# A change to a kernel

A Trainium2 kernel in raw Bass. Each change is traced through the code before it is run; then its result is given, and at the end why.

## The inputs

From the reference program:

~~~python
D_MODEL = 1024
BATCH = 1
SEQ = 1024
DEPTH = 1
DEC_BATCH = 1
DEC_SEQ = 64
PAST_LEN = 256
CHUNK = 64
MIX_WIDTH = D_MODEL
RWKV_WIDTH = MIX_WIDTH // 2
RWKV_HEAD = 64
RWKV_HEADS = RWKV_WIDTH // RWKV_HEAD
DECAY_LORA = 32
AAA_LORA = 32
GATE_LORA = 64
GLA_WIDTH = MIX_WIDTH - RWKV_WIDTH
GLA_HEADS = 4
GLA_DV = GLA_WIDTH // GLA_HEADS
GLA_DK = GLA_DV // 2
GLA_KEY_WIDTH = GLA_HEADS * GLA_DK
GLA_GATE_RANK = 16
GLA_TAU = 16.0
RWKV_PROJ = 3 * RWKV_WIDTH + DECAY_LORA + AAA_LORA + GATE_LORA
GLA_PROJ = 2 * GLA_KEY_WIDTH + GLA_WIDTH + GLA_GATE_RANK + GLA_WIDTH
IN_PROJ = RWKV_PROJ + GLA_PROJ
N_GROUPS = 4
EXPERTS_PER_GROUP = 4
N_EXPERTS = N_GROUPS * EXPERTS_PER_GROUP
TOP_K = 2
D_EXPERT = 512
RMS_EPS = 1e-6
LNX_EPS = 64e-5
kernel_name = "rwkv7_gla_hier_moe_streaming_step"
~~~

The reference program's inputs, by name, type and shape:

~~~text
x_prompt: float32 [1, 1024, 1024]
x_sample: float32 [1, 64, 1024]
c_prompt: float32 [1, 1024]
c_sample: float32 [1, 1024]
state_rwkv_shift: float32 [1, 1, 1664]
state_rwkv_wkv: float32 [1, 1, 8, 64, 64]
state_gla_kv: float32 [1, 1, 4, 64, 128]
w_ada: float32 [1, 1024, 6144]
b_ada: float32 [1, 6144]
norm1_g: float32 [1, 1024]
norm2_g: float32 [1, 1024]
w_in: float32 [1, 1024, 3216]
mu_shift: float32 [1, 1664]
w0: float32 [1, 512]
w_decay_up: float32 [1, 32, 512]
a0: float32 [1, 512]
w_a_up: float32 [1, 32, 512]
w_g_up: float32 [1, 64, 512]
k_k: float32 [1, 512]
k_a: float32 [1, 512]
r_k: float32 [1, 8, 64]
lnx_w: float32 [1, 512]
lnx_b: float32 [1, 512]
w_gla_gate_up: float32 [1, 16, 256]
b_gla_gate: float32 [1, 256]
gla_norm_g: float32 [1, 512]
w_out: float32 [1, 1024, 1024]
w_router_group: float32 [1, 1024, 4]
b_router_group: float32 [1, 4]
w_router_expert: float32 [1, 1024, 16]
b_router_expert: float32 [1, 16]
w_expert_gate: float32 [1, 16, 1024, 512]
w_expert_up: float32 [1, 16, 1024, 512]
w_expert_down: float32 [1, 16, 512, 1024]
w_ada_final: float32 [1024, 2048]
b_ada_final: float32 [2048]
normf_g: float32 [1024]
~~~

## The kernel

This version passes the check below. Parts that the changes do not touch are left out, as marked.

~~~python
from contextlib import ExitStack
import concourse.bass as bass
from concourse import mybir
F32 = mybir.dt.float32
I32 = mybir.dt.int32
U32 = mybir.dt.uint32
ALU = mybir.AluOpType
ACT = mybir.ActivationFunctionType
AX_X = mybir.AxisListType.X
P = 128
D = 1024
KT = D // P
SEQ = 1024
DEC = 64
T = SEQ + DEC
NP = SEQ // P
NT = NP + 1
# ... lines 18 to 22 left out
NE, NG, EG = 16, 4, 4
DE = 512
S_MAIN, S_OVER = P, 64
TAILS = [64, 48, 48, 32, 32, 32, 16, 16, 16] + [0] * (NE - 9)
S_MAX = S_MAIN + 64
def tail_of(p):
    return TAILS[p]
def tail_places():
    at, places = 0, []
# ... lines 32 to 37 left out
TAIL_AT = tail_places()
T_TAIL = NE
CAP = T + S_OVER
TAIL_ROWS = max(TAIL_AT[p] + TAILS[p] for p in range(NE))
T_OVER = NE + -(-TAIL_ROWS // P)
NBO = max((2 * T - sum(S_MAIN + tail_of(p) for p in range(k)) + k * (S_OVER - 1)) // S_OVER for k in range(2, NE + 1))
# ... lines 44 to 59 left out
def build(nc, a, o, debug=None):
    ctx = ExitStack()
    with ctx:
# ... lines 63 to 66 left out
        def dram(name, shape, dt=F32):
            return nc.dram_tensor(name, shape, dt, kind="Internal").ap()
        d = {
# ... lines 70 to 73 left out
            "xs": dram("expert_inputs", (NE * CAP, D)),
# ... lines 75 to 80 left out
            "after": sb("after", [P, P]),
# ... lines 82 to 99 left out
            "earlier": sb("earlier", [P, 4, 4]),
# ... lines 101 to 135 left out
        then(V.tensor_tensor(beats[:, :, :], ahead[:, :, :], c["earlier"][:, :, :], ALU.is_gt))
        then(V.tensor_reduce(out=out, in_=beats[:, :, :], axis=AX_X, op=ALU.add))
# ... lines 138 to 147 left out
    then(V.tensor_reduce(out=le, in_=tmp16[:, :, :].rearrange("p g e -> p e g"), axis=AX_X, op=ALU.add))
# ... lines 149 to 157 left out
    then(V.tensor_reduce(out=c["row_f"][:, :], in_=c["slot32"][:, :, :], axis=AX_X, op=ALU.add))
# ... lines 159 to 161 left out
def need(eng, sem, value):
    if not isinstance(value, int) or value > 0:
        eng.wait_ge(sem, value)
def reg(eng, value):
    return value if isinstance(value, int) else eng.to_reg(value)
def modulation_block(nc, a, d, c, psum):
    with nc.cleanup_on_exit(), ExitStack() as ctx:
# ... lines 169 to 220 left out
        xs = a["x_sample"].rearrange("a t d -> (a t) d")
# ... lines 222 to 230 left out
        def _(sp):
            sp.dma_start(cs[0:1, :], a["c_prompt"]).then_inc(c_loaded, 16)
            sp.dma_start(cs[1:2, :], a["c_sample"]).then_inc(c_loaded, 16)
            def x_tiles(which):
                for n in which:
                    sp.dma_start(xin[0:rows_of(n), n, :], xp[n * P:(n + 1) * P, :] if n < NP else xs).then_inc(x_loaded[n], 16)
# ... lines 237 to 252 left out
        def _(pool):
# ... lines 254 to 270 left out
            for p_ in range(NE):
                for i, v in enumerate((S_MAIN + TAILS[p_], T_TAIL * P - S_MAIN + TAIL_AT[p_])):
# ... lines 273 to 276 left out
            nc.gpsimd.iota(first_row_i[:, :], [[CAP, NE]], base=0, channel_multiplier=0).then_inc(route_consts, 1)
            pool.wait_ge(route_consts, 2)
            nc.gpsimd.tensor_scalar(c["earlier"][:, :, :], earlier_i[:, :, :], 0.0, -1e-37, ALU.is_gt, ALU.mult).then_inc(route_consts, 1)
# ... lines 280 to 408 left out
def projection_block(nc, a, d, c, banks):
    with nc.cleanup_on_exit(), ExitStack() as ctx:
        sems = {}
        def sg(name):
            if name not in sems:
                sems[name] = nc.alloc_semaphore(name=name)
            return sems[name]
# ... lines 416 to 439 left out
        CHUNKS = ((0, 352), (352, 704), (704, T))
# ... lines 441 to 455 left out
        def gla_done(eng, name):
            slot, use, _ = GLA[name]
            eng.wait_ge(sg(slot + "_done"), use)
# ... lines 459 to 463 left out
        def of_bank(first, i, rows=P):
            three = banks[0:rows, 512 * first:512 * first + 1536].rearrange("p (c t) -> p c t", c=3)
# ... lines 466 to 472 left out
        def col(name, j):
            return par[:, bass.ds(PC[name] + j, 1)]
        @block.sync
        def _(sp):
            def w_load(n, at, m=P):
                sp.dma_start(W[n][:, :, 0:m], w_in[:, :, bass.ds(at, m)]).then_inc(sg("w_loaded_" + n), 16)
# ... lines 479 to 482 left out
            def mod_load(j, u):
                w_, b_, at, _ = mod_piece(j, u)
                need(sp, sg("ada_done"), 3 * j + u)
                sp.dma_start(w_mod[:, :, :], w_[:, :, bass.ds(at, 512)]).then_inc(sg("ada_loaded"), 16)
                need(sp, sg("ada_added"), 3 * j + u)
                for r in range(4):
                    sp.dma_start(b_mod[32 * r:32 * r + 32, :], b_[:, bass.ds(at + P * r, P)].to_broadcast([32, P])).then_inc(sg("ada_loaded"), 16)
            def up_load(j):
                need(sp, sg("g_done"), j)
                for lo, hi, name in ((0, 32, "w_decay_up"), (32, 64, "w_a_up"), (64, 128, "w_g_up")):
                    sp.dma_start(up[lo:hi, :], a[name][0][:, bass.ds(j * P, P)]).then_inc(sg("up_loaded"), 16)
# ... lines 494 to 528 left out
            def fetch(lo, hi):
                first = feat.rearrange("(f p) t -> p f t", p=P)[:, lo:hi, 0:P]
                sp.dma_start(c["feats0"][:, lo:hi, :], first).then_inc(sg("first_fetched"), 16)
# ... lines 532 to 552 left out
        def _(pool):
# ... lines 554 to 560 left out
            def store(n, row, src, ready):
                need(pool, sg("made_" + n), ready)
                pool.dma_start(feat[bass.ds(row * P, P), :], src[:, :]).then_inc(sg("stored_" + n), 16)
            def mod_store(j, u):
                *_, at = mod_piece(j, u)
                need(pool, sg("ada_added"), 3 * j + u + 1)
                for r in range(4):
                    pool.dma_start(d["mod"][:, bass.ds(at + P * r, P)], mod[32 * r:32 * r + 2, :]).then_inc(sg("ada_stored"), 16)
            def features(j):
# ... lines 570 to 577 left out
                pool.dma_start(feat[bass.ds((F_V + j) * P, P), :], mix["v"][:, :]).then_inc(sg("stored_V"), 16)
# ... lines 579 to 593 left out
        def out_of(first, i, rows=P):
            lo, hi = CHUNKS[i]
            return banks[0:rows, 512 * (first + i):512 * (first + i) + hi - lo]
        @block.tensor
        def _(pe):
            def project(dst, w):
                for i, (lo, hi) in enumerate(CHUNKS):
                    for q in range(KT):
                        mm = pe.matmul(out_of(dst, i), w[:, q, :], hT[:, q, lo:hi], start=q == 0, stop=q == KT - 1)
                return mm
            def raise_rank(dst, lo_row, hi_row, src):
                for i, (lo, hi) in enumerate(CHUNKS):
                    mm = pe.matmul(out_of(dst, i), up[lo_row:hi_row, :], src[lo_row:hi_row, lo:hi], start=True, stop=True)
                return mm
            def head_sums(dst, src):
                for i, (lo, hi) in enumerate(CHUNKS):
                    mm = pe.matmul(out_of(dst, i), c["headones"][:, :], src[:, lo:hi], start=True, stop=True)
# ... lines 611 to 621 left out
            for i, (lo, hi) in enumerate(CHUNKS):
                for q in range(KT):
                    if i == 0:
                        pe.wait_ge(sg(("h_even", "h_odd")[q % 2]), q // 2 * 2 + 2)
                    mm = pe.matmul(out_of(B, i), W["v"][:, q, :], hT[:, q, lo:hi], start=q == 0, stop=q == KT - 1)
# ... lines 627 to 664 left out
            def gate_rank(p):
                pe.wait_ge(sg("dg_made"), 1)
                pe.wait_ge(sg("gate_up_loaded"), 128)
                for i, (lo, hi) in enumerate(CHUNKS):
                    mm = pe.matmul(out_of(B, i), gate_up[:, p, :], dg[:, lo:hi], start=True, stop=True)
# ... lines 670 to 673 left out
            for i, (lo, hi) in enumerate(CHUNKS):
                for s in range(2):
                    for r in range(4):
                        mm = pe.matmul(banks[32 * r:32 * r + 32, 512 * (A + i):512 * (A + i) + hi - lo], W["k"][:, 2 * r + s, 0:32],
                                       hT[:, 2 * r + s, lo:hi], start=s == 0, stop=s == 1)
# ... lines 679 to 697 left out
        def _(act):
# ... lines 699 to 708 left out
            def take(n, src, done, index):
                need(act, sg(n + "_mixed"), done * 2)
                unpack(n, src, sg(n + "_read"))
                nc.scalar.copy(raw[n][:, SEQ + 1:SEQ + 2], sh[:, index]).then_inc(sg(n + "_before"), 1)
# ... lines 713 to 722 left out
            def features(j):
                act.wait_ge(sg("k_done"), j + 1)
                take("k", A, j, bass.ds(4 + j, 1))
# ... lines 726 to 729 left out
                take("r", B, j, bass.ds(j, 1))
# ... lines 731 to 746 left out
                nc.scalar.activation(c["decay_mid"][:, bass.ds(j, 1), :].rearrange("p a n -> p (a n)"), mid[:, :], ACT.Exp).then_inc(sg("mid_made"), 1)
                act.wait_ge(sg("v_done"), j + 2)
                take("v", A, j, bass.ds(8 + j, 1))
# ... lines 750 to 765 left out
            def decays(p):
# ... lines 767 to 781 left out
                nc.scalar.activation(c["gla_mid"][:, bass.ds(p, 1), :].rearrange("p a n -> p (a n)"), mid[:, :], ACT.Exp).then_inc(sg("mid_made"), 1)
            def out_gate(p, i, src):
                buf, name, before = ((t1, "og0", "made_W"), (t2, "og1", "made_G"))[i]
                gla_done(act, ("ga", "gb")[i] + str(p))
                act.wait_ge(sg(before), NJ + p)
# ... lines 787 to 803 left out
        def _(dve):
# ... lines 805 to 842 left out
            def features(j):
# ... lines 844 to 846 left out
                token_mix("k", mix["k"], col("mu", j + 4), "k_mixed", bass.ds(4 + j, 1), 3 * j + 1)
# ... lines 848 to 853 left out
                token_mix("r", mix["r"], col("mu", j), "r_mixed", bass.ds(j, 1), 3 * j + 2)
# ... lines 855 to 863 left out
                nc.vector.tensor_scalar(t3[:, :], sig_a[:, :], col("ka", j), omka[:, bass.ds(j, 1)], ALU.mult, ALU.add).then_inc(sg("ka_made"), 1)
# ... lines 865 to 878 left out
                token_mix("v", mix["v"], col("mu", j + 8), "v_mixed", bass.ds(8 + j, 1), 3 * j + 3)
# ... lines 880 to 904 left out
                ends(c["decay_end"], j, bass.ds(j, 1))
            for j in range(NJ):
                features(j)
            def pair_of_heads(p):
# ... lines 909 to 932 left out
                ends(c["gla_end"], i, bass.ds(p, 1))
# ... lines 934 to 946 left out
def recurrence_block(nc, a, o, d, c, psum):
    with nc.cleanup_on_exit(), ExitStack() as ctx:
        sems = {}
        def sg(name):
            if name not in sems:
                sems[name] = nc.alloc_semaphore(name=name)
            return sems[name]
# ... lines 954 to 965 left out
        S, Ss = sb("S", [P, NJ, 64]), sb("Ss", [P, NJ, P])
# ... lines 967 to 984 left out
        def w(eng, name, value):
            need(eng, sg(name), value)
# ... lines 987 to 1002 left out
        def steps(eng, front, after_first=None):
# ... lines 1004 to 1010 left out
        def _(sp):
            def store(n, m):
                w(sp, "x1_made", 2 * (n + 1))
                sp.dma_start(d["x1"][bass.ds(n * P, m), :], x1[0:m, :]).then_inc(sg("x1_stored"), 16)
# ... lines 1015 to 1017 left out
                sp.dma_start(d["h2"][bass.ds(n * P, m), :], h2[0:m, :]).then_inc(sg("h2_stored"), 16)
            def load_feats(n, u, m):
                before = reg(sp, n - 1)
                for name in ("O_done", "Y_done", "yg_made", "yr_made"):
                    w(sp, name, before)
                cols = bass.ds(n * P, m)
                for lo, hi in ((0, 16), (16, 28), (28, 40)) if n else ((F_EARLY, F_TILES),):
                    sp.dma_start(feats[u][:, lo:hi, 0:m], feat[:, lo:hi, cols]).then_inc(sg(f"feats{u}_loaded"), 16)
            def load_x(n, m):
                w(sp, "x1_made", 2 * n)
                sp.dma_start(x[0:m, :], x_all[0 if m == P else 1][bass.ds(n * P if m == P else 0, m), :]).then_inc(sg("x_loaded"), 16)
# ... lines 1029 to 1047 left out
            for e in range(NE):
                for lo, hi in ((0, P), (P, S_MAX)):
                    sp.dma_start(d["xs"][e * CAP + lo:e * CAP + hi, :], x1[0:hi - lo, :]).then_inc(sg("xs_zeroed"), 16)
# ... lines 1051 to 1071 left out
        def _(pe):
# ... lines 1073 to 1143 left out
            def first_level(n, u, m, n1):
                F = feats[u]
                def start():
                    w(pe, f"feats{u}_loaded", 24 * (n + 2 - u) - 32 * (1 - u))
# ... lines 1148 to 1366 left out
        def _(pool):
# ... lines 1368 to 1376 left out
            def front(n, u, m, n0, n1, n2, m_next):
# ... lines 1378 to 1382 left out
                if n >= 2:
# ... lines 1384 to 1386 left out
                    for i in range(2):
                        pool.indirect_dma_start(out=d["xs"], out_offset=bass.IndirectOffsetOnAxis(ap=c["row"][:, n - 2, i:i + 1], axis=0),
                                                in_=h2[:, :], in_offset=None).then_inc(sg("h2_scattered"), 16)
            steps(pool, front)
            front(8, 0, DEC, 8, 9, 10, 0)
            pool.wait_ge(sg("h2_scattered"), 32 * (NP - 1))
        @block.scalar
        def _(act):
# ... lines 1395 to 1438 left out
            def front(n, u, m, n0, n1, n2, m_next):
                first = isinstance(n, int) and n == 0
                back.n2 = reg(act, 2 * n)
                yc, gvar, var, norm, ht = back(n0, P)
                def take(bank, dst, name, free=None, scale=1.0):
                    if free:
                        w(act, free, n0)
                    w(act, name + "_done", n1)
                    nc.scalar.activation(dst, bank, ACT.Copy, scale=scale).then_inc(sg(name + "_read"), 1)
# ... lines 1448 to 1462 left out
                take(psum[6][0:m, :], tB[0:m, :], "TB", "SU_done")
                xk(n, 2, m)
                take(psum[6][0:m, :], tV[0:m, :], "TV", "Y_done")
                first or yc()
                take(psum[7][0:m, :], tGV[0:m, :], "TGV", "O_done")
                first or gvar()
                take(psum[6][0:m, :], tK[0:m, :], "TK", "SU_done")
                xk(n, 3, m)
                take(psum[6][0:m, 0:256], tKI[0:m, :], "TKI", "U_done")
                first or var()
# ... lines 1473 to 1477 left out
                if not first and m_next:
# ... lines 1479 to 1482 left out
                take(psum[6][0:m, :], Gn[0:m, :], "G", None, -1.0)
                if m_next:
                    lt(n + 1, m_next, n1, n2)
                if not first and m_next:
                    ht(0)
                    ht(1)
                take(psum[6][0:m, :], SA[0:m, :], "SA", "Y_done")
                w(act, "SU_done", n0)
                w(act, "yg_made", n0)
                take(psum[3][:, :].rearrange("p (a b) -> p a b", a=4)[:, :, 0:m], Os[:, :, 0:m], "O")
# ... lines 1493 to 1497 left out
                take(psum[7][:, :].rearrange("p (a b) -> p a b", a=4)[:, :, 0:m], Ys[:, :, 0:m], "Y")
# ... lines 1499 to 1517 left out
        def _(dve):
# ... lines 1519 to 1539 left out
            def back(n, u, m, r, n0):
# ... lines 1541 to 1565 left out
                def norm():
                    w(dve, "x1_rstd", n0)
                    if n <= NP:
                        w(dve, "h2_scattered", 32 * (n - 1))
# ... lines 1570 to 1575 left out
                def rt():
                    w(dve, "rt_done", n0)
                    nc.vector.tensor_tensor(c["logits"][0:m, bass.ds(n - 1, 1), :].rearrange("p a b -> p (a b)"), psum[0 if n == NP else 7][0:m, 0:NG + NE], rbias[0:m, :], ALU.add).then_inc(sg("rt_read"), 1)
# ... lines 1579 to 1607 left out
            def front(n, u, m, n0, n1, n2, m_next):
                first = isinstance(n, int) and n == 0
                mu, yg, yr, add, norm, rt = back(n, u, P, 0, n0)
                at = bass.ds(n, 1)
# ... lines 1612 to 1635 left out
                first or mu()
                update(2)
                scaled_states()
                first or yg()
# ... lines 1640 to 1647 left out
                first or yr()
# ... lines 1649 to 1655 left out
                if not first and m_next:
# ... lines 1657 to 1671 left out
                if not first and m_next:
# ... lines 1673 to 1690 left out
            dve.wait_ge(sg("state_turned"), 1)
            dve.wait_ge(sg("G_kept"), 1)
            nc.vector.tensor_copy(S[:, :, :], psum[7][:, 0:256].rearrange("p (a b) -> p a b", a=4)).then_inc(sg("state_taken"), 1)
            nc.vector.tensor_copy(G[:, :, :], gin[:, :, :]).then_inc(sg("state_taken"), 1)
            dve.wait_ge(sg("state_taken"), 2)
            front(8, 0, DEC, 8, 9, 10, 0)
            keep(1)
            route(V, then, c, NP - 2, sg("either_made"))
            ahead_add, ahead_norm, ahead_rt = back(8, 0, P, 0, 8)[3:]
            mu, yg, yr, add, norm, rt = back(9, 1, DEC, 1, 9)
            for stage in (mu, yg, yr):
                stage()
            ranks(NP - 2)
            ahead_add(0)
            ahead_add(1)
            ahead_norm()
            add(0)
            add(1)
            norm()
            ahead_rt()
            dve.wait_ge(sg("rt_read"), 8)
            route(V, then, c, NP - 1, sg("either_made"))
            rt()
            dve.wait_ge(sg("G_kept"), 2)
            dve.wait_ge(sg("rt_read"), 9)
def experts_block(nc, a, d, c, psum, final_rows):
    with nc.cleanup_on_exit(), ExitStack() as ctx:
        sems = {}
        def sg(name):
            if name not in sems:
                sems[name] = nc.alloc_semaphore(name="moe_" + name)
            return sems[name]
        def sb(name, shape, dt=F32):
            return ctx.enter_context(nc.sbuf_tensor("moe_" + name, shape, dt))
        ident, ones, after, logits, share = c["ident"], c["ones"], c["after"], c["logits"], c["share"]
        slots, block_expert = c["slots"], c["block_expert"]
        E4, E44 = [P, NT, 4], [P, NT, 4, 4]
        E16 = [P, NT, NG, EG]
        ALL = [P, NT, NE]
        PAD = 8
        lg, ex, prob, taken4 = [sb(n, E4) for n in ("lg", "ex", "prob", "taken4")]
        le, place4, chosen, rank = [c[n] for n in ("le", "place4", "chosen", "rank")]
        picked = [sb(f"picked{i}", E4) for i in range(2)]
        pg, emax, v1, v2 = [sb(n, [P, NT]) for n in ("pg", "emax", "v1", "v2")]
        count_i, count = sb("count_i", [P, 32], I32), sb("count", [P, 32])
        main_at, tail_by, over_by = [sb(n, [P, NE]) for n in ("main_at", "tail_by", "over_by")]
        over_i, nblk_i = sb("over_i", [P, NE], I32), sb("nblk_i", [P, NE], I32)
        nblk, end, start = [sb(n, [P, NE]) for n in ("nblk", "end", "start")]
        place, total_s = [sb(n, [P, NE]) for n in ("place", "total_s")]
        taken_place = sb("taken_place", [P, 2, NE])
        size, tail_at = taken_place[:, 0, :], taken_place[:, 1, :]
        earlier16_i, earlier16 = sb("earlier16_i", [P, NE, NE], I32), sb("earlier16", [P, NE, NE])
        order_f, order = sb("order_f", [1, NE]), sb("order", [1, NE], I32)
        slot, past1, past2 = [sb(n, ALL) for n in ("slot", "past1", "past2")]
        taken = sb("taken", [P, NT, 2, NE])
        ended = sb("ended", [P, NBO, NE])
        loads = ended[:, 0:NE, :]
        be, slot_f = sb("be", [P, NBO]), sb("slot_f", [P, NT, 2])
        used = sb("used", [1, 1], I32)
        over_row_f, over_row = sb("over_row_f", [1, NBO]), sb("over_row", [1, NBO], I32)
        past_row_f, past_row = sb("past_row_f", [1, NE]), sb("past_row", [1, NE], I32)
        wg, wu = [sb(n, [P, 2, KT, DE]) for n in ("wg", "wu")]
        wd = sb("wd", [P, 2, DE // P, D])
        xg, xgo = sb("xg", [P, 2, D]), sb("xgo", [P, D])
        xT = sb("xT", [P, 2, KT, S_MAX])
        xTt, xTo = sb("xTt", [P, KT, P]), sb("xTo", [P, KT, P])
        sil, hid = [sb(n, [P, DE // P, S_MAX]) for n in ("sil", "hid")]
        found = sil[:, :, :].rearrange("p a s -> p (a s)")[:, 0:2 * NE * NE].rearrange("p (i e n) -> p i e n", i=2, e=NE)
        silo, hido = [sb(n, [P, 2, 256]) for n in ("silo", "hido")]
        hoT = sb("hoT", [P, 2, 2, P])
        yrow, ytail, yo = sb("yrow", [P, 2, D]), sb("ytail", [P, 2, 512]), sb("yo", [P, 2, 512])
        gate = a["w_expert_gate"].rearrange("l e (k p) n -> p (l e) k n", p=P)
        up = a["w_expert_up"].rearrange("l e (k p) n -> p (l e) k n", p=P)
        down = a["w_expert_down"].rearrange("l e (k p) n -> p (l e) k n", p=P)
        TILES = []
        for p_ in range(NE):
            if tail_of(p_) and TAIL_AT[p_] % P == 0:
                TILES.append(("tail", TAIL_AT[p_] // P))
            TILES.append(("main", p_))
        def loads_of(i):
            kind, at = TILES[i]
            return 1 if kind == "main" else len([p_ for p_ in range(NE) if tail_of(p_) and TAIL_AT[p_] // P == at])
        def loaded(i):
            return 16 * sum(loads_of(j) for j in range(i % 2, i + 1, 2))
        def tail_tile(g):
            return TILES.index(("tail", g))
        def main_tile(p):
            return TILES.index(("main", p))
        def new_tail(p):
            return TAIL_AT[p + 1] // P if p + 1 < NE and tail_of(p + 1) and TAIL_AT[p + 1] % P == 0 else None
        GAPS = [(lo, hi) for lo, hi in zip([TAIL_AT[p_] + tail_of(p_) for p_ in range(NE)], TAIL_AT[1:] + [(T_OVER - T_TAIL) * P]) if hi > lo]
        TAILED = [p_ for p_ in range(NE) if tail_of(p_)]
        def wide(p):
            return 64 if tail_of(p) > 32 else 32
        STORES = [sum(P // wide(p_) for p_ in TAILED if p_ % 2 == u) for u in range(2)]
        def stores_before(p):
            return sum(P // wide(i) for i in TAILED if i < p and i % 2 == p % 2)
        block = ctx.enter_context(nc.Block())
        def w(eng, name, value):
            need(eng, sg(name), value)
        def passes(eng, step):
            eng.wait_ge(sg("blocks_made"), 3)
            n = eng.value_load(block_expert[0:1, NBO:NBO + 1], min_val=0, max_val=NPASS // 2)
            with eng.Fori(0, NPASS // 2) as k:
                with eng.If_lt(eng.to_reg(k + 0), n):
                    step(2 * k)
# ... lines 1797 to 1805 stand in the diff
                sp.dma_start(wd[:, u], down[:, bass.ds(e, 1)].rearrange("p e k n -> p (e k) n")).then_inc(sg(f"down{u}_loaded"), 16)
            def tail_out(p):
                if tail_of(p) == 0:
                    return
                sp.wait_ge(sg("ytail_read"), p + 1)
                n, by = tail_of(p), wide(p)
                cols = 8 * by
                row = T_TAIL * P + TAIL_AT[p]
                for g in range(P // by):
                    sp.dma_start(d["y"][row:row + n, cols * g:cols * (g + 1)],
                                 ytail[by * g:by * g + n, p % 2, 0:cols]).then_inc(sg(f"ytail{p % 2}_stored"), 16)
            sp.dma_start(xg[:, 0, :], d["h2"][(NP - 1) * P:NP * P, :]).then_inc(sg("h2_loaded0"), 16)
# ... lines 1818 to 1826 stand in the diff
                        sp.dma_start(d["y"][(T_OVER + i) * P:(T_OVER + i + 1) * P, :], xTo[:, :, :].rearrange("p k n -> p (k n)")).then_inc(sg("y_zeroed"), 16)
                    for lo, hi in GAPS:
                        sp.dma_start(d["y"][T_TAIL * P + lo:T_TAIL * P + hi, :], xTo[0:hi - lo, :, :].rearrange("p k n -> p (k n)")).then_inc(sg("y_zeroed"), 16)
                    for r in range(2):
                        for i, at in enumerate((5, 7, 6)):
                            sp.dma_start(final_rows[:, r, i, :], d["mod"][r:r + 1, at * D:(at + 1) * D].to_broadcast([P, D])).then_inc(sg("rows_loaded"), 16)
                    sp.dma_start(xgo[:, :], a["normf_g"].rearrange("(l n) -> l n", l=1).to_broadcast([P, D])).then_inc(sg("rows_loaded"), 16)
                load(sp.value_load(order[0:1, p:p + 1], min_val=0, max_val=NE - 1), p % 2, p - 1)
                if p >= 2:
                    tail_out(p - 2)
            def step(k):
                for u in range(2):
                    load(sp.value_load(block_expert[0:1, bass.ds(2 * k + u, 1)], min_val=0, max_val=NE - 1), u, sp.to_reg(2 * k + NE + u - 1))
            passes(sp, step)
            for u in range(2):
                sp.wait_ge(sg(f"ytail{u}_stored"), 16 * STORES[u])
            sp.sem_inc(sg("tails_out"), 1)
        @block.gpsimd
        def _(pool):
            nc.gpsimd.iota(count_i[:, :], [[1, 32]], base=0, channel_multiplier=0).then_inc(sg("iotas_made"), 1)
            nc.gpsimd.iota(earlier16_i[:, :, :], [[1, NE], [-1, NE]], base=0, channel_multiplier=0).then_inc(sg("iotas_made"), 1)
            pool.wait_ge(sg("iotas_made"), 2)
            nc.gpsimd.tensor_scalar(earlier16[:, :, :], earlier16_i[:, :, :], 0.0, -0.5, ALU.is_gt, ALU.mult).then_inc(sg("earlier_made"), 1)
            nc.gpsimd.tensor_copy(count[:, :], count_i[:, :]).then_inc(sg("count_made"), 1)
            pool.wait_ge(sg("earlier_made"), 1)
            pool.wait_ge(sg("count_made"), 1)
            nc.gpsimd.memset(xg[DEC:P, 1, :], 0.0).then_inc(sg("lanes_made"), 1)
            for u, m in ((0, P), (1, DEC)):
                pool.wait_ge(sg(f"h2_loaded{u}"), 16)
                pool.wait_ge(sg("rows_found"), u + 1)
                for i in range(2):
# ... lines 1858 to 1864 stand in the diff
            def take(i):
                kind, at = TILES[i]
                w(pool, "turned1", i - 1)
                if kind == "main":
                    pool.dma_start(xg[:, i % 2, :], d["xs"][bass.ds(first_row(at), P), :]).then_inc(sg(f"x{i % 2}_loaded"), 16)
                    return
                for p in range(NE):
                    n, lane = tail_of(p), TAIL_AT[p] - at * P
                    if n and 0 <= lane < P:
                        pool.dma_start(xg[lane:lane + n, i % 2, :], d["xs"][bass.ds(first_row(p) + S_MAIN, n), :]).then_inc(sg(f"x{i % 2}_loaded"), 16)
            def tail(p):
                n, at = tail_of(p), TAIL_AT[p]
                if n == 0:
                    return
                for h in range(2):
# ... lines 1880 to 1887 stand in the diff
                if kind == "main":
                    tail(p - 1)
                take(i)
            tail(NE - 1)
            pool.wait_ge(sg("past_rows_made"), 1)
            pool.wait_ge(sg("zero_made"), 1)
            for u in range(2):
                pool.wait_ge(sg(f"x{u}_loaded"), loaded(len(TILES) - 2 + (len(TILES) + u) % 2))
            for e in range(NE):
                r = pool.value_load(past_row[0:1, e:e + 1], min_val=0, max_val=NE * CAP - S_OVER)
                pool.dma_start(d["xs"][bass.ds(r, S_OVER), :], xTo[0:S_OVER, :, :].rearrange("p k n -> p (k n)")).then_inc(sg("past_zeroed"), 16)
            pool.wait_ge(sg("past_zeroed"), 16 * NE)
            pool.wait_ge(sg("rows_made"), 2)
            def step(k):
                pool.wait_ge(sg("turned1"), pool.to_reg(k + len(TILES)))
                for u in range(2):
                    r = pool.value_load(over_row[0:1, bass.ds(2 * k + u, 1)], min_val=0, max_val=NE * CAP - S_OVER)
                    pool.dma_start(xgo[64 * u:64 * u + 64, :], d["xs"][bass.ds(r, S_OVER), :]).then_inc(sg("xo_loaded"), 16)
            passes(pool, step)
        @block.tensor
        def _(pe):
            def tail_rank(u):
                done = [c["either"][:, NP - 1, :]] if u else []
                pe.matmul(psum[2 * u][:, 0:NE], after[:, :], c["either"][:, NP - 1 + u, :], start=True, stop=False)
                for v in done:
                    pe.matmul(psum[2 * u][:, 0:NE], ones[:, :], v, start=False, stop=False)
                pe.matmul(psum[2 * u][:, 0:NE], ones[:, :], c["taken_so_far"][:, :], start=False, stop=True).then_inc(sg("ranked"), 1)
            tail_rank(0)
            pe.wait_ge(sg("either_made"), 1)
            tail_rank(1)
            for i, v in enumerate((c["either"][:, NP - 1, :], c["either"][:, NP, :], c["taken_so_far"][:, :])):
                mm = pe.matmul(psum[1][:, 0:NE], ones[:, :], v, start=i == 0, stop=i == 2)
            mm.then_inc(sg("counted"), 1)
            def turn(xt, h):
                for q in range(4):
                    mm = pe.transpose(psum[3 + h][:, q * P:(q + 1) * P], xt[:, (4 * h + q) * P:(4 * h + q + 1) * P], ident[:, :])
                mm.then_inc(sg(f"turned{h}"), 1)
            def turn_tile(i, tails):
                pe.wait_ge(sg(f"x{i % 2}_loaded"), loaded(i))
                for h in range(2):
                    w(pe, f"turn{h}_read", i)
                    if h == 0:
                        w(pe, "ytail_read", tails)
                    turn(xg[:, i % 2, :], h)
            def product(p, wt, bank, t0):
                n = S_MAIN + tail_of(p)
                for i in range(2):
                    for q in range(KT):
                        mm = pe.matmul(bank[:, i * n:(i + 1) * n], wt[:, p % 2, q, (t0 + i) * P:(t0 + i + 1) * P], xT[:, p % 2, q, 0:n],
                                       start=q == 0, stop=q == KT - 1)
                return mm
            def gate_up(p):
                u, loaded = p % 2, 16 * (p // 2 + 1)
                for h in range(2):
                    pe.wait_ge(sg(f"turn{h}_read"), main_tile(p) + 1)
                w(pe, "tail_placed", min(p + 1, len(TAILED)))
                pe.wait_ge(sg(f"gate{u}_loaded"), loaded)
                w(pe, "sil_made", 2 * p - 1)
                product(p, wg, psum[0], 0).then_inc(sg("gate_half"), 1)
                pe.wait_ge(sg(f"up{u}_loaded"), loaded)
                w(pe, "hid_made", 2 * p - 1)
                product(p, wu, psum[1], 0).then_inc(sg("up_half"), 1)
                if new_tail(p) is not None:
                    turn_tile(tail_tile(new_tail(p)), p)
                w(pe, "sil_made", 2 * p)
                product(p, wg, psum[2], 2).then_inc(sg("gate_done"), 1)
                w(pe, "hid_made", 2 * p)
                product(p, wu, psum[7], 2).then_inc(sg("up_done"), 1)
            def down_rows(p):
                u, n, by = p % 2, tail_of(p), wide(p)
                pe.wait_ge(sg(f"down{u}_loaded"), 16 * (p // 2 + 1))
                for h in range(2):
                    w(pe, "y_read", 2 * p - 1 + h)
                    for q in range(DE // P):
                        pe.wait_ge(sg("hid_made"), 2 * p + 1 + q // 2)
                        mm = pe.matmul(psum[5 + h][:, :], hid[:, q, 0:S_MAIN], wd[:, u, q, 512 * h:512 * h + 512], start=q == 0, stop=q == DE // P - 1)
                    if h == 0 or n:
                        mm.then_inc(sg("rows_done"), 1)
                if n:
                    pe.wait_ge(sg("turn0_read"), main_tile(min(p + 1, NE - 1)) + 1)
                    for q in range(DE // P):
                        for g in range(P // by):
                            mm = pe.matmul(psum[3][by * g:by * g + n, 0:8 * by], hid[:, q, S_MAIN:S_MAIN + n], wd[:, u, q, 8 * by * g:8 * by * (g + 1)],
                                           start=q == 0, stop=q == DE // P - 1)
                mm.then_inc(sg("down_done"), 1)
            def over_pass(k):
                now, loaded = pe.to_reg(k + len(TILES) + 1), pe.to_reg(16 * k + 16 * (NE // 2 + 1))
                before, overs = pe.to_reg(k + len(TILES)), pe.to_reg(2 * k + 2)
                at = [pe.to_reg(2 * k + i) for i in (1, 2, 3, 4)]
                pe.wait_ge(sg("xo_loaded"), pe.to_reg(32 * k + 32))
                for h in range(2):
                    w(pe, f"turn{h}_read", before)
                    if h == 0:
                        pe.wait_ge(sg("ytail_read"), len(TAILED))
                    else:
                        w(pe, "hoT_made", overs)
                    turn(xgo[:, :], h)
                for u in range(2):
                    for h in range(2):
                        w(pe, f"turn{h}_read", now)
                    for name, wt, bank, done, read, reado in (("gate", wg, psum[2 * u], "gate_done", "sil_made", "silo_made"),
                                                              ("up", wu, psum[1 + 6 * u], "up_done", "hid_made", "hido_made")):
                        pe.wait_ge(sg(read), 2 * NE - 1 + u)
                        w(pe, reado, at[u])
                        w(pe, f"{name}{u}_loaded", loaded)
                        for q in range(KT):
                            for h in range(2):
                                mm = pe.matmul(bank[64 * h:64 * h + 64, 0:256], xTo[:, q, 64 * u:64 * u + 64],
                                               wt[:, u, q, 256 * h:256 * h + 256], start=q == 0, stop=q == KT - 1)
                        mm.then_inc(sg(done), 1)
                for u in range(2):
                    w(pe, "hido_made", at[u + 2])
                    w(pe, "hoT_made", at[u + 1])
                    for q in range(2):
                        mm = pe.transpose(psum[4][:, q * P:(q + 1) * P], hido[:, u, q * P:(q + 1) * P], ident[:, :])
                    mm.then_inc(sg("hido_turned"), 1)
                    w(pe, "hoT_made", at[u + 2])
                    w(pe, f"down{u}_loaded", loaded)
                    pe.wait_ge(sg("y_read"), 2 * NE - 1 + u)
                    w(pe, "yo_read", at[u])
                    for q in range(DE // P):
                        for g in range(2):
# ... lines 2010 to 2022 left out
        def _(act):
# ... lines 2024 to 2031 left out
            def put_tail(g):
                w(act, "tail_placed", len([i for i in TAILED if TAIL_AT[i] < g * P]))
                put(xTt[:, 0:4, :], tail_tile(g) + 1)
            def put_main(p):
                w(act, "up_done", p - 1)
                put(xT[:, p % 2, 0:4, 0:S_MAIN], main_tile(p) + 1)
            def halves(bank, p):
                return bank[:, 0:2 * (S_MAIN + tail_of(p))].rearrange("p (a b) -> p a b", a=2)
            def expert(p):
                n = S_MAIN + tail_of(p)
# ... lines 2042 to 2053 left out
                for h in range(2):
                    if h == 0 or tail_of(p):
# ... lines 2056 to 2061 left out
                if tail_of(p):
# ... lines 2063 to 2065 left out
            def over_pass(k):
                now, before = act.to_reg(k + len(TILES) + 1), act.to_reg(2 * k + NE)
# ... lines 2068 to 2070 left out
                w(act, "up_done", before)
# ... lines 2072 to 2076 left out
                for u in range(2):
# ... lines 2078 to 2080 left out
                    for g in range(2):
                        act.dma_start(d["y"][bass.ds(2 * S_OVER * k + T_OVER * P + S_OVER * u, S_OVER), 512 * g:512 * g + 512],
# ... lines 2083 to 2098 left out
        def _(dve):
# ... lines 2100 to 2131 left out
            V.tensor_copy(order[0:1, :], order_f[0:1, :]).then_inc(sg("order_made"), 1)
# ... lines 2133 to 2138 left out
            def sizes():
# ... lines 2140 to 2147 left out
                then(V.tensor_scalar(main_at[:, :], place[:, :], float(S_MAIN), None, ALU.mult))
# ... lines 2149 to 2152 left out
            def rows():
                then(V.tensor_tensor(slot[:, :, :], rank[:, :, :], each(main_at), ALU.add))
                then(V.scalar_tensor_tensor(past1[:, :, :], rank[:, :, :], float(S_MAIN), each(tail_by), ALU.is_ge, ALU.mult))
# ... lines 2156 to 2201 left out
            def put_tail(g):
                w(dve, "tail_placed", len([i for i in TAILED if TAIL_AT[i] < g * P]))
                put(xTt[:, 4:8, :], tail_tile(g) + 1)
            def put_main(p):
                w(dve, "up_done", p - 1)
                put(xT[:, p % 2, 4:8, 0:S_MAIN], main_tile(p) + 1)
            def halves(bank, p):
                return bank[:, 0:2 * (S_MAIN + tail_of(p))].rearrange("p (a b) -> p a b", a=2)
            def expert(p):
                n = S_MAIN + tail_of(p)
# ... lines 2212 to 2222 left out
            def over_pass(k):
                now, before = dve.to_reg(k + len(TILES) + 1), dve.to_reg(2 * k + NE)
# ... lines 2225 to 2227 left out
                w(dve, "up_done", before)
# ... lines 2229 to 2255 left out
def combine_block(nc, a, o, d, c, rows, banks):
    with nc.cleanup_on_exit(), ExitStack() as ctx:
        sems = {}
        def sg(name):
            if name not in sems:
                sems[name] = nc.alloc_semaphore(name="final_" + name)
            return sems[name]
# ... lines 2263 to 2273 left out
        TILES = [(n, P if n < NP else DEC) for n in range(NT)]
        POOLED = [n for n, m in TILES if 3 <= n < NP]
# ... lines 2276 to 2278 left out
        def w(eng, name, value):
            need(eng, sg(name), value)
        @block.sync
        def _(sp):
            for n, m in TILES:
                sp.wait_ge(sg(f"y{max(n - 2, 0)}_loaded"), 32)
                sp.dma_start(x[0:m, n, :], d["x1"][n * P:n * P + m, :]).then_inc(sg(f"x{n}_loaded"), 16)
# ... lines 2286 to 2299 left out
        def _(pool):
            nc.gpsimd.memset(eps[:, :], RMS_EPS).then_inc(sg("eps_made"), 1)
            for n, m in TILES:
                for i, y in enumerate((y1, y2)):
                    pool.indirect_dma_start(out=y[0:m, n, :], out_offset=None, in_=d["y"],
                                            in_offset=bass.IndirectOffsetOnAxis(ap=slots[0:m, n, i:i + 1], axis=0)).then_inc(sg(f"y{n}_loaded"), 16)
# ... lines 2306 to 2310 left out
        def _(pe):
# ... lines 2312 to 2314 left out
            for n, m in TILES:
                pe.wait_ge(sg("diag_made"), 2 * n + 2)
                pe.wait_ge(sg(f"y{n}_loaded"), 32)
# ... lines 2318 to 2326 left out
        def _(act):
# ... lines 2328 to 2330 left out
            for n, m in TILES:
# ... lines 2332 to 2334 left out
            for n, m in TILES:
# ... lines 2336 to 2342 left out
        def _(dve):
            V = nc.vector
            def head(n, m):
# ... lines 2346 to 2348 left out
                dve.wait_ge(sg(f"x{n}_loaded"), 16)
                dve.wait_ge(sg("y_gated"), n + 1)
                V.tensor_tensor(pair(n)[0:m, :], pair(n)[0:m, :], x[0:m, n, :], ALU.add).then_inc(sg("x2_made"), 1)
            def tail(n, m):
# ... lines 2353 to 2359 left out
            for n, m in TILES:
                head(n, m)
                if n:
                    tail(n - 1, P)
            tail(NP, DEC)
# ... lines 2365 to 2371 left out
def kernel(**inputs):
# ... lines 2373 to 2377 left out
    for name in INPUTS:
        arrays[name] = np.ascontiguousarray(inputs[name])
        a[name] = nc.dram_tensor(name, arrays[name].shape, F32, kind="ExternalInput").ap()
    o = [nc.dram_tensor(f"out_{i}", s, F32, kind="ExternalOutput").ap() for i, s in enumerate(OUTPUTS)]
# ... lines 2382 to 2384 left out
~~~

## The check

Each version is built for the chip and then run in the instruction-level simulator with its race detector on. The run must end, and the outputs must be finite and agree with the reference within bounds. A version can fail by a data race, a semaphore race, a deadlock, NaN or inf, wrong values, a read of memory that it has not written, or a refusal by the build. The simulator fills memory that was never written with NaN and refuses most reads of bytes that still belong to an earlier tile.

## Change 1, to the kernel above

~~~diff
--- before.py
+++ after.py
@@ -1797,9 +1797,23 @@
                     step(2 * k + 1)
         @block.sync
         def _(sp):
+            def first_tokens():
+                sp.wait_ge(sg("lanes_made"), 1)
+                sp.wait_ge(sg("h2_scattered"), 64)
+                for i in range(2):
+                    kind, at = TILES[i]
+                    for p in range(NE):
+                        n, lane, lo = (tail_of(p), TAIL_AT[p] - at * P, S_MAIN) if kind == "tail" else (P if p == at else 0, 0, 0)
+                        if n and 0 <= lane < P:
+                            r = sp.value_load(order[0:1, p:p + 1], min_val=0, max_val=NE - 1) * CAP
+                            sp.dma_start(xg[lane:lane + n, i, :], d["xs"][bass.ds(r + lo, n), :]).then_inc(sg(f"x{i}_loaded"), 16)
+                for u in range(2):
+                    sp.wait_ge(sg(f"x{u}_loaded"), loaded(u))
             def load(e, u, before):
                 w(sp, "gate_done", before)
                 sp.dma_start(wg[:, u], gate[:, bass.ds(e, 1)].rearrange("p e k n -> p (e k) n")).then_inc(sg(f"gate{u}_loaded"), 16)
+                if before == -1:
+                    first_tokens()
                 w(sp, "up_done", before)
                 sp.dma_start(wu[:, u], up[:, bass.ds(e, 1)].rearrange("p e k n -> p (e k) n")).then_inc(sg(f"up{u}_loaded"), 16)
                 w(sp, "down_done", before)
@@ -1818,9 +1832,6 @@
             sp.dma_start(xg[0:DEC, 1, :], d["h2"][NP * P:NP * P + DEC, :]).then_inc(sg("h2_loaded1"), 16)
             sp.wait_ge(sg("order_made"), 1)
             for p in range(NE):
-                if p == 1:
-                    for u in range(2):
-                        sp.wait_ge(sg(f"x{u}_loaded"), loaded(u))
                 if p == 5:
                     sp.wait_ge(sg("zero_made"), 1)
                     for i in range(NPASS):
@@ -1858,7 +1869,6 @@
                     pool.indirect_dma_start(out=d["xs"], out_offset=bass.IndirectOffsetOnAxis(ap=c["row"][0:m, NP - 1 + u, i:i + 1], axis=0),
                                             in_=xg[0:m, u, :], in_offset=None).then_inc(sg("h2_scattered"), 16)
             pool.wait_ge(sg("order_made"), 1)
-            pool.wait_ge(sg("lanes_made"), 1)
             pool.wait_ge(sg("h2_scattered"), 64)
             def first_row(p):
                 return pool.value_load(order[0:1, p:p + 1], min_val=0, max_val=NE - 1) * CAP
@@ -1880,8 +1890,6 @@
                     pool.wait_ge(sg(f"turn{h}_read"), tail_tile(at // P) + 1)
                 w(pool, "up_done", p - 1)
                 nc.gpsimd.tensor_copy(xT[:, p % 2, :, S_MAIN:S_MAIN + n], xTt[:, :, at % P:at % P + n]).then_inc(sg("tail_placed"), 1)
-            take(0)
-            take(1)
             nc.gpsimd.memset(xTo[:, :, :], 0.0).then_inc(sg("zero_made"), 1)
             for i in range(2, len(TILES)):
                 kind, p = TILES[i]
~~~

### Trace

1. The diff, hunk by hunk.
- Hunk 1 adds `first_tokens()` on the sync queue. It waits on `lanes_made` 1 and `h2_scattered` 64, loads tiles 0 and 1 from `d["xs"]` into `xg[:, 0]` and `xg[:, 1]` with increments on `x0_loaded` and `x1_loaded`, then waits for `loaded(0)` and `loaded(1)`. `load` calls it under `if before == -1`, after the gate DMA.
- Hunk 2 removes the sync waits on `x{u}_loaded` at `p == 1`.
- Hunk 3 removes `pool.wait_ge(sg("lanes_made"), 1)`.
- Hunk 4 removes `take(0)` and `take(1)` from the pool queue.

2. When is `first_tokens` traced? The main loop calls `load(..., p % 2, p - 1)`, so `before` is -1 only at `p = 0`. For p = 1 to 15 it is 0 to 14. In `step`, `before` is `sp.to_reg(2 * k + NE + u - 1)`, a register, and `before == -1` is evaluated in Python while tracing. What a register object returns for `==` against an int is not in the printed lines, and the Trainium skill does not say. With ordinary object comparison it is False and nothing is emitted. This stays an open builder point and does not carry the verdict.

3. The tiles. `TAILS` starts 64, 48, 48, 32. `tail_places` is left out. `gate_up` turns a tail tile only through `new_tail(p)`, which looks at `p + 1`, and expert 0 has a tail of 64 that `tail(0)` reads through `tail_tile(at // P)`. This fits `TAIL_AT[0] = 0`, so `TILES[0] = ("tail", 0)` and `TILES[1] = ("main", 0)`. Without straddling, tile 0 holds expert 0 at lanes 0 to 63 and expert 1 at lanes 64 to 111; a second 48 would end at 160. Lanes 112 to 127 are then unloaded, and the exact places rest on the unseen helper.

4. Do the new loads match the removed `take`? For `i = 0`, the tuple is `(tail_of(p), TAIL_AT[p] - 0, S_MAIN)`. The condition `n and 0 <= lane < P` and the source row `r + 128` are those of `take`. The count is the number of p with a tail and `TAIL_AT[p] // P == 0`, which is `loads_of(0)`, so `x0_loaded` reaches `loaded(0)`: 32 for two loads. For `i = 1`, the conditional expression yields the whole tuple `(P if p == at else 0, 0, 0)`. Only p = 0 has n = 128, giving `xg[0:128, 1, :]` from row `r`. `x1_loaded` reaches 16 = `loaded(1)`. Later totals are unchanged: `loaded(2)` = 48 comes after pool's `take(2)`.

5. Are the operands legal? These are plain float32 DRAM to SBUF copies with 4 KiB contiguous rows and a register offset. The sync queue already issues `bass.ds(e, 1)` from a `value_load` of `order`, behind `sp.wait_ge(sg("order_made"), 1)`, which precedes the loop. The largest row is 15 × 1152 + 128 + 64 = 17472, below `NE * CAP` = 18432. Three extra registers are loaded on sync; no printed line bounds them.

6. Write after read on `xg`. The scatters read `xg[0:128, 0]` and `xg[0:64, 1]`, two each, 4 × 16 = 64 on `h2_scattered`. The new loads overwrite those bytes only after `sp.wait_ge(sg("h2_scattered"), 64)`. 64 is the full total of this block's `moe_h2_scattered`, so no partial sum meets it. The same wait orders the scatters' writes into `d["xs"]` before the new reads.

7. Write after write on `xg`. The sync loads of `h2` into both halves are waited on by pool through `h2_loaded{u}` before the scatters, so they precede 64 as well. The memset `xg[DEC:P, 1, :]` is overwritten by the main tile load, and `sp.wait_ge(sg("lanes_made"), 1)` closes that pair. Lanes 112 to 127 of `xg[:, 0]` keep finite `h2` rows from the first load, so the transposes read written bytes.

8. Does pool lose anything by dropping its `lanes_made` wait? Its next write into `xg[:, 1]` is `take(3)`, behind `w(pool, "turned1", 2)`. That turn needs `x1_loaded` 16, which comes from a DMA issued after sync's `lanes_made` wait. The memset is therefore ordered before it through the chain.

9. Can the new waits on sync form a cycle? Before `first_tokens`, sync has issued both `h2` loads, passed `order_made` and issued the gate load of expert 0. `lanes_made` needs only pool's own earlier instructions. `h2_scattered` needs `h2_loaded{u}`, already issued, and `rows_found`, whose increments are left out. The sync DMAs now delayed are the up and down weights of expert 0. Pool formerly waited on `h2_scattered` before any token tile existed, so `rows_found` cannot depend on products that use those weights. The waits on `x0_loaded` and `x1_loaded` are met by sync's own DMAs. The `p == 5` block with `zero_made` comes later and pool now reaches that memset sooner.

10. A semaphore with two writers. `x0_loaded` is now raised by sync's DMAs and then by pool's. Could `take(2)` add 16 while a wait for 32 is open? In pool's loop, `TILES[2]` is main 1 under the placing of step 3, so `tail(0)` waits on `turn{h}_read` 1, and `take(2)` waits on `turned1` 1. That increment follows `pe.wait_ge(x0_loaded, 32)`, so all tile 0 data has landed first.

11. Sync's own wait for 32 is a separate waiter. Nothing makes `take(2)` follow it directly: `turned1` 1 depends on the PE's wait, not on sync's. Sync could in principle observe 48. Since the 16 from `take(2)` can only begin after the counter has fully reached 32, the wait is first met by the same two DMAs on every schedule. For `x1_loaded`, `take(3)` follows `turned1` 2, which follows the full 16. The removed waits at `p == 1` had the same values and are replaced one for one, earlier in the stream.

12. Mixed queues. The Trainium skill, DMA: Bandwidth & Descriptors, warns that two DMAs in flight on one semaphore can fill each other's count, and that hardware-generated DMAs post part of their 16 at once. Here the two tile 0 loads are waited on only at their sum, 32, and step 10 keeps later DMAs out of flight until then. Whether one semaphore may be raised from both a software and a hardware descriptor queue, the Trainium skill does not say; `xo_loaded` and the other printed semaphores give no such case.

13. Remaining pool waits. The later wait on `loaded(len(TILES) - 2 + ...)` uses totals that step 4 preserved. The zeroing of `d["xs"]` rows comes after it and so after sync's reads.

14. Weighing. No race, cycle or miscount follows from the printed lines. The riskiest new access is sync's write into `xg[:, i]` over bytes that the scatters read and the memset wrote; `sp.wait_ge(sg("h2_scattered"), 64)` and `sp.wait_ge(sg("lanes_made"), 1)` close it. Two builder points stay open: the register compared with -1, and the semaphores shared by sync and pool DMAs. Either would show as a refusal by the build. The forecast is a pass.

Verdict before the run: it passes the check (chance of passing: 66 in 100).

### Result

The version failed with a data race.

~~~text
RaceCondition: Serialization hazard (Pool instruction with Q7 core 0 writing SBUF partitions 64-79 then Pool instruction with Q7 core 4 writing SBUF partitions 64-79): the earlier instruction is Pool instruction #263 and engine Pool is only synchronized with Pool instructions through #262 when the current instruction issues; two Q7 cores both reading, or both writing, the same 16 SBUF partitions at the same time can corrupt data and hang the Pool engine (seen on trn2 hardware). Make the Pool engine wait for the earlier instruction's completion before it issues the current one.
Earlier instruction:
I-11663 :  PL Memset wait:S[moe_count_made]>=1 out=[dt.float32@moe_xg_set+132096:[[2048, 64], [1, 1024]]] mode=Const constant=0  update:S[moe_lanes_made]++1
Current instruction:
I-11682 :  PL Memset wait:S[moe_h2_scattered]>=64 out=[dt.float32@moe_xTo_set:[[1024, 128], [1, 1024]]] mode=Const constant=0  update:S[moe_zero_made]++1
~~~

## Trying a fix

Two Pool memsets collide. #263 writes `xg[DEC:P, 1, :]`, partitions 64-127; Q7 cores count from the operand's start partition, so core 0 writes 64-79. The current memset writes `xTo[:, :, :]` from partition 0, so core 4 writes 64-79. Its `h2_scattered` wait covers the scatters, and Pool is known complete only through #262. Hunk 3 removed `pool.wait_ge(sg("lanes_made"), 1)`, the only wait that counts #263; sync's new wait on it holds sync alone. Step 8 looked only for Pool's next write to `xg`, not its next compute instruction. A repair can make Pool wait for `lanes_made` before the `xTo` memset. Directly in front of it is the narrowest place. Later printed Pool compute in this block starts at partition 0, so its core mapping matches that memset.

~~~diff
--- before.py
+++ after.py
@@ -1891,4 +1891,5 @@
                 w(pool, "up_done", p - 1)
                 nc.gpsimd.tensor_copy(xT[:, p % 2, :, S_MAIN:S_MAIN + n], xTt[:, :, at % P:at % P + n]).then_inc(sg("tail_placed"), 1)
+            pool.wait_ge(sg("lanes_made"), 1)
             nc.gpsimd.memset(xTo[:, :, :], 0.0).then_inc(sg("zero_made"), 1)
             for i in range(2, len(TILES)):
~~~

The wait makes the first memset complete before the second issues, so no two cores share partitions 64-79. `lanes_made` is raised once, by an earlier Pool instruction, so two waiters at 1 bring no cycle and no miscount. The remaining risk is a fault hidden by the early stop, chiefly around `x0_loaded` and `x1_loaded`, now raised from both sync and Pool; the turns order Pool's increments after the counts awaited. A pass is likely. Chance of passing: 88 in 100.

The patched version stopped with an error in the simulator.

~~~text
RuntimeError: Attempt to update semaphore #107 moe_x0_loaded in software dma but it must start at 0 and instead its value is 32
~~~

### A second try, on top of the first

The first fault is gone: the run now stops at another fault that it hid. `moe_x0_loaded` holds 32, likely sync's two tile 0 loads of 16 each, when Pool's first DMA on it, `take(2)`, arrives. A software DMA needs its semaphore at 0 at its first use. Hunk 1 made sync raise `x{i}_loaded`; hunk 4 removed Pool's `take(0)` and `take(1)`, which started it from 0. `x1_loaded` has the same slip: 16 before `take(3)`. A repair can give sync's loads semaphores of their own. Then `loaded(i)` must count tiles 0 and 1 alone and start later totals at tiles 2 and 3; `turn_tile` must await the matching semaphore. Pool's final wait uses `loaded` and follows.

~~~diff
--- before.py
+++ after.py
@@ -1772,5 +1772,5 @@
             return 1 if kind == "main" else len([p_ for p_ in range(NE) if tail_of(p_) and TAIL_AT[p_] // P == at])
         def loaded(i):
-            return 16 * sum(loads_of(j) for j in range(i % 2, i + 1, 2))
+            return 16 * sum(loads_of(j) for j in range(i % 2 + (2 if i > 1 else 0), i + 1, 2))
         def tail_tile(g):
             return TILES.index(("tail", g))
@@ -1807,7 +1807,7 @@
                         if n and 0 <= lane < P:
                             r = sp.value_load(order[0:1, p:p + 1], min_val=0, max_val=NE - 1) * CAP
-                            sp.dma_start(xg[lane:lane + n, i, :], d["xs"][bass.ds(r + lo, n), :]).then_inc(sg(f"x{i}_loaded"), 16)
+                            sp.dma_start(xg[lane:lane + n, i, :], d["xs"][bass.ds(r + lo, n), :]).then_inc(sg(f"first{i}_loaded"), 16)
                 for u in range(2):
-                    sp.wait_ge(sg(f"x{u}_loaded"), loaded(u))
+                    sp.wait_ge(sg(f"first{u}_loaded"), loaded(u))
             def load(e, u, before):
                 w(sp, "gate_done", before)
@@ -1933,5 +1933,5 @@
                 mm.then_inc(sg(f"turned{h}"), 1)
             def turn_tile(i, tails):
-                pe.wait_ge(sg(f"x{i % 2}_loaded"), loaded(i))
+                pe.wait_ge(sg(f"x{i % 2}_loaded" if i > 1 else f"first{i}_loaded"), loaded(i))
                 for h in range(2):
                     w(pe, f"turn{h}_read", i)
~~~

Sync alone raises `first0_loaded` and `first1_loaded`; Pool alone raises `x0_loaded` and `x1_loaded`, from 0. `take(2)` and `take(3)` still follow sync's loads through the PE's waits and `turned1`, so the reuse of `xg` and the later zeroing of `d["xs"]` stay ordered. Two semaphores are added. The risk is an unseen line that awaits the old totals, or a further hidden fault; the printed users of `loaded` agree, so a pass is likely. Chance of passing: 86 in 100.

The patched version passed the check.

The passing run bears out both repairs together; the run between them had already shown the race gone, while no run tested the `first1_loaded` half alone. The patched version was not run on a chip. It cures both faults. Pool's `xTo` memset may no longer overlap the `xg` one, and two more semaphores are used. The lines of hunk 3 are another place for the Pool wait. That `take(2)` is Pool's first DMA on `x0_loaded` follows from the printed loop, which starts at 2; that the 32 comes from the tails of experts 0 and 1 rests on the left-out `tail_places`.

## Why change 1 failed

Consecutive Pool instructions are no barrier between Q7 cores (the Trainium skill, GPSIMD Engine Reference). Disjoint tensors do not help; Pool's own `lanes_made` wait protected the pair. The message reports corruption and hangs on trn2; the chip was not run.

The second rule, from the Trainium skill, DMA: Bandwidth & Descriptors ("must be 0 at first DMA use"), as the simulator's message applies it: a semaphore must be 0 at its first software DMA use. Sync's loads found it at 0; the simulator's message holds Pool's first software DMA to the same, and that one found 32. Pool as sole user kept the rule.

The trace in hindsight. Step 8 assumed that the wait guarded the bytes of `xg[:, 1]` alone. Step 9 noted that "pool now reaches that memset sooner" and tested it only for cycles.

The printed code held a sign: Pool waits on its own `earlier_made` and `count_made` just before the `xg[DEC:P, 1, :]` memset, which touches neither tensor. That suggests a memset starting at partition 64 is fenced from its Pool neighbours, with `lanes_made` as the fence behind it.

Step 12 asked the question behind the second fault, whether sync and Pool DMAs may share a semaphore, and left it open. Its "does not say" overlooked the second rule above. Step 14 then said that it "would show as a refusal by the build"; the build went through, and the simulator stopped the run instead. Step 14's "No race, cycle or miscount follows from the printed lines" is false too. The counts and the order in steps 4, 10 and 11 hold under step 3's placing, but right totals do not make Pool's first DMA on a shared semaphore find it at 0. The register compared with -1 brought no refusal, and the patched version passed with that line in place.

To carry over. When a change removes a wait of Pool on its own semaphore, find the Pool compute instructions that may now issue before the earlier one completes, and compare the partitions that both read or both write, not the tensors alone. If different Q7 cores, counted from each operand's start partition, serve the same 16 partitions, check that some wait on Pool, direct or through another engine, or an explicit drain of Pool still holds the later one until the earlier one's completion. When a change lets another engine raise a semaphore that Pool's DMAs raise, check that Pool's first DMA on it still finds it at 0. Separate semaphores with the totals split, as in the second patch, ensure that.
